# A change to a kernel

A Trainium2 kernel in raw Bass. Each change is traced through the code before it is run; then its result is given, and at the end why.

## The inputs

From the reference program:

~~~python
D_MODEL = 1024
BATCH = 1
SEQ = 1024
DEPTH = 1
DEC_BATCH = 8
DEC_SEQ = 8
PAST_LEN = 2048
PAGE_SIZE = 128
D_ATTN = D_MODEL // 2
D_CONV = D_MODEL - D_ATTN
HEAD_DIM = 64
N_HEADS = D_ATTN // HEAD_DIM
N_KV_HEADS = 2
KV_DIM = N_KV_HEADS * HEAD_DIM
WINDOW = 128
BLOCK = 128
CONV_WIDTH = 31
CONV_GROUPS = 8
MEM_LEN = 256
MEM_HEADS = 4
MEM_HEAD_DIM = D_MODEL // MEM_HEADS
N_GROUPS = 4
EXPERTS_PER_GROUP = 8
N_EXPERTS = N_GROUPS * EXPERTS_PER_GROUP
TOP_K = 2
D_EXPERT = D_MODEL // 4
D_IN = D_ATTN + 2 * KV_DIM + 2 * D_CONV
EPS = 1e-6
NEG_INF = -1e30
kernel_name = 'hymba_swa_conformer_hmoe_step'
~~~

The reference program's inputs, by name, type and shape:

~~~text
x_prompt: float32 [1, 1024, 1024]
x_sample: float32 [8, 8, 1024]
cache_swa_k: float32 [1, 8, 128, 2, 64]
cache_swa_v: float32 [1, 8, 128, 2, 64]
state_conv: float32 [1, 8, 30, 512]
cache_mem_k: float32 [1, 8, 256, 4, 256]
cache_mem_v: float32 [1, 8, 256, 4, 256]
mem_prompt: float32 [1, 256, 1024]
norm_mix_g: float32 [1, 1024]
w_in: float32 [1, 1024, 1792]
q_norm_g: float32 [1, 64]
k_norm_g: float32 [1, 64]
attn_sinks: float32 [1, 8]
conv_dw_w: float32 [1, 31, 512]
conv_dw_b: float32 [1, 512]
conv_ln_g: float32 [1, 512]
conv_ln_b: float32 [1, 512]
w_out: float32 [1, 1024, 1024]
norm_xa_g: float32 [1, 1024]
norm_mem_g: float32 [1, 1024]
w_mq: float32 [1, 1024, 1024]
w_mk: float32 [1, 1024, 1024]
w_mv: float32 [1, 1024, 1024]
mq_norm_g: float32 [1, 256]
mk_norm_g: float32 [1, 256]
w_mo: float32 [1, 1024, 1024]
norm_ffn_g: float32 [1, 1024]
w_router_group: float32 [1, 1024, 4]
b_router_group: float32 [1, 4]
w_router_expert: float32 [1, 1024, 32]
b_router_expert: float32 [1, 32]
w_exp_gate: float32 [1, 32, 1024, 256]
w_exp_up: float32 [1, 32, 1024, 256]
w_exp_down: float32 [1, 32, 256, 1024]
~~~

## The kernel

This version passes the check below. Parts that the changes do not touch are left out, as marked.

~~~python
import numpy as np
import concourse.bass as bass
from concourse import mybir
from contextlib import ExitStack
D = 1024
DC = D // 128
SEQ, DEC_B, DEC_T = 1024, 8, 8
NS = DEC_B * DEC_T
NTOK = SEQ + NS
HEADS, HD, KVH = 8, 64, 2
CONV, TAPS = 512, 31
CC = CONV // 128
# ... lines 13 to 15 left out
NG, EPG = 4, 8
NE, FE = 32, 256
# ... lines 18 to 23 stand in the diff
CONSTS = [("ident", 128), ("mean", 128), ("dist", 256), ("dist_s", 192), ("tri", 128), ("ones", 128),
          ("iota", 128), ("tri33", 33), ("tok", NT), ("thr", 8), ("o16", OVER)]
# ... lines 26 to 31 left out
def shape_constants():
    c = np.zeros((128, NCONST), np.float32)
    p = np.arange(128)
    def put(name, v):
        c[:v.shape[0], CAT[name][0]:CAT[name][1]] = v
# ... lines 37 to 44 left out
    put("dist_s", np.concatenate([np.where(dc < 128, dc, MASKED), np.where(same & (dn >= 0), dn, MASKED)], 1))
    put("tri", (p[:, None] < p[None, :]) * 1.0)
    put("ones", np.ones((128, 128)))
    put("iota", np.tile(p[None, :], (128, 1)))
    put("tri33", (np.arange(32)[:, None] < np.arange(33)[None, :]) * 1.0)
    tok = np.zeros((128, NT))
# ... lines 51 to 57 stand in the diff
def rows_of(s):
    return NS if s == 0 else 128
def build(nc, i, o):
    f32 = mybir.dt.float32
    i32 = mybir.dt.int32
# ... lines 63 to 66 left out
    with ctx:
        def sb(name, cols, dt=f32, rows=128):
            return ctx.enter_context(nc.sbuf_tensor(name, [rows, cols], dt))
        def sem(name):
            return ctx.enter_context(nc.semaphore(name))
        W = sb("W", 38912)
        RIN, ROUT, RMQ, RMO = 0, 14336, 22528, 30720
        G = sb("G", 12800)
# ... lines 75 to 79 left out
        sink8 = sb("sink8", 8)
        br_bc = sb("br_bc", 36)
        dwT = sb("dwT", CC * TAPS)
        LG = sb("LG", NT * 36)
# ... lines 84 to 90 stand in the diff
        st = sb("st", 96)
        def view(base, off, *dims):
            n = int(np.prod(dims))
            v = base[:, off:off + n]
            if len(dims) == 2:
                return v.rearrange("p (a b) -> p a b", a=dims[0])
            if len(dims) == 3:
                return v.rearrange("p (a b c) -> p a b c", a=dims[0], b=dims[1])
            if len(dims) == 4:
                return v.rearrange("p (a b c d) -> p a b c d", a=dims[0], b=dims[1], c=dims[2])
            return v
# ... lines 102 to 109 left out
        XR = [view(G, 4096 + 1024 * r, D) for r in range(4)]
# ... lines 111 to 119 left out
        S = view(W, RMO, HEADS, 256)
# ... lines 121 to 157 left out
        tri, ones, iota, tri33, tok, thr, o16 = (rc(n) for n in ("tri", "ones", "iota", "tri33", "tok", "thr", "o16"))
        _r = [512]
        def rt(*dims):
            v = view(G, _r[0], *dims)
            _r[0] += int(np.prod(dims))
            return v
        down8, R_M1, R_M2, RT9, R_T9, R_PG, R_E2 = rt(8), rt(NT), rt(NT), rt(NT), rt(NT), rt(NT), rt(NT)
        R_OG, R_K4, R_EG = rt(NT, NG), rt(NT, NG), rt(NT, NG)
        R_SEL, R_T8, R_K8, R_O1, R_O2 = (rt(NT, EPG) for _ in range(5))
        RO, RP3 = rt(2 * NT, NE), rt(2 * NT, NE)
        RM3, RA3 = rt(NT, NE), rt(NT, NE)
        RM, RA = RM3.rearrange("p t e -> p (t e)"), RA3.rearrange("p t e -> p (t e)")
# ... lines 170 to 176 stand in the diff
        ZG = [view(W, ROUT + 1024 * r, D) for r in range(2)]
        HG = [view(W, ROUT + 2048 + 1024 * r, DC, 128) for r in range(2)]
        YB = [view(W, ROUT + 4096 + 1024 * r, D) for r in range(2)]
# ... lines 180 to 188 stand in the diff
        z3_d = nc.dram_tensor("z3_scratch", [NTOK, D], f32).ap()
        y_d = nc.dram_tensor("y_scratch", [NSLOT * 128, D], f32).ap()
        xs_flat = i["x_sample"].rearrange("b t d -> (b t) d")
        xp_flat = i["x_prompt"].rearrange("b t d -> (b t) d")
        def tok_rows(t, s):
            return t[SEQ:NTOK, :] if s == 0 else t[(s - 1) * 128:s * 128, :]
        def x_rows(s):
# ... lines 196 to 198 left out
        def ring(name, n):
            return [sem(f"{name}{r}") for r in range(n)]
        M = {n: sem(n) for n in """c_in small_in wmk_in wmv_in win_in wout_in wmq_in wmo_in dist_in wr_in skv_in rconst_in
# ... lines 202 to 208 left out
            conv_tap halo ln1_done xc_ready ln_sq ln_diag ln3_done ln2_done lnr_ready ln_rs v_act ln_exp ct_ready wo_done x1_ready
# ... lines 210 to 217 stand in the diff
            "q2_ssq": ("qk_ssq", 2 + 2 * NT),
# ... lines 219 to 249 left out
            "r_ov": ("r_arg", 3),
# ... lines 251 to 266 stand in the diff
        for name, first in ALIAS.items():
            while first in ALIAS:
                first = ALIAS[first]
            M[name] = M[first]
# ... lines 271 to 277 stand in the diff
            return ap[:, None, :].to_broadcast([ap.shape[0], n, ap.shape[1]])
        def key_range(s):
            return (0, 192) if s == 0 else (128, 256) if s == 1 else (0, 256)
        def load_expert(eng, e, u, landed):
            if isinstance(e, int):
                g, up, dn = i["w_exp_gate"][0, e], i["w_exp_up"][0, e], i["w_exp_down"][0, e]
            else:
                g, up, dn = (i[n][0, bass.ds(e, 1)].rearrange("o a b -> (o a) b")
                             for n in ("w_exp_gate", "w_exp_up", "w_exp_down"))
            eng.dma_start(WGU[u][:, :, 0:FE], g.rearrange("(c p) n -> p c n", p=128)).then_inc(landed, 16)
            eng.dma_start(WGU[u][:, :, FE:2 * FE], up.rearrange("(c p) n -> p c n", p=128)).then_inc(landed, 16)
            eng.dma_start(WD[u], dn.rearrange("(c p) n -> p c n", p=128)).then_inc(landed, 16)
        def load_rows(eng, dst, src, landed):
# ... lines 291 to 300 stand in the diff
            kc = i["consts"]
# ... lines 302 to 312 left out
            for dst, name, n in ((GMK, "mk_norm_g", MHD), (gk_bc[:, :], "k_norm_g", HD), (sink_bc[:, :], "attn_sinks", HEADS),
                                 (br_bc[:, 0:NG], "b_router_group", NG), (br_bc[:, NG:36], "b_router_expert", NE)):
                sp.dma_start(dst, i[name].to_broadcast([128, n])).then_inc(M["small_in"], 16)
            mem = i["mem_prompt"][0]
            for m in range(2):
                sp.dma_start(XR[m], mem[m * 128:(m + 1) * 128, :]).then_inc(x_in[m], 16)
            load_rows(sp, w_mk, i["w_mk"][0], M["wmk_in"])
            load_rows(sp, w_mv, i["w_mv"][0], M["wmv_in"])
            for s in range(2):
                sp.dma_start(XR[s + 2][0:rows_of(s), :], x_rows(s)).then_inc(x_in[s + 2], 16)
# ... lines 323 to 331 left out
            sp.dma_start(DIST_S[0:NS, :], kc[0:NS, CAT["dist_s"][0]:CAT["dist_s"][1]]).then_inc(M["skv_in"], 16)
            sp.wait_ge(M["mv_done"], 4)
            wo = i["w_out"][0]
            for kv in range(2):
                sp.dma_start(w_out[64 * kv:64 * kv + 64, 0:4, :],
# ... lines 337 to 345 stand in the diff
            for it in range(NT + 2):
                s1, s3 = it, it - 2
                if s3 >= 0:
                    sp.wait_ge(M["x1_ready"], 2 * s3 + 2)
                    k = (s3 + 2) % 4
                    sp.dma_start(tok_rows(x1_d, s3), XR[k][0:rows_of(s3), :]).then_inc(x1_out[k], 16)
                if 2 <= it + 2 < NT:
# ... lines 353 to 357 left out
                    sp.dma_start(XR[k], x_rows(it + 2)).then_inc(x_in[k], 16)
# ... lines 359 to 383 left out
                if s3 == 6 or s3 == 7:
                    s = s3 - 6
                    sp.wait_ge(x1_out[s], 32)
                    sp.dma_start(XR[s][0:rows_of(s), :], tok_rows(x1_d, s)).then_inc(x1_in[s], 16)
# ... lines 388 to 393 left out
            for it in range(NT + 2):
                s1, s2, s3 = it, it - 1, it - 2
                if it == 0:
# ... lines 397 to 403 stand in the diff
                    if it + 2 == 3:
                        sp.wait_ge(x1_out[3], 32)
                    sp.dma_start(XR[k], tok_rows(x1_d, it + 2)).then_inc(x1_in[k], 16)
                if s2 == 0:
                    for b in range(2, DEC_B):
                        sp.wait_ge(M["mvb_used"], b - 1)
# ... lines 410 to 416 stand in the diff
                        load_expert(sp, e, e, wexp_in[e])
                if s1 == NT - 1:
                    sp.wait_ge(M["mq_done"], AFTER["mq_done"] + 2 * NT)
                    load_expert(sp, 2, 2, wexp_in[2])
            sp.wait_ge(M["mo_done"], AFTER["mo_done"] + 2 * NT)
            load_expert(sp, 3, 3, wexp_in[3])
# ... lines 423 to 462 stand in the diff
        def _(pool):
# ... lines 464 to 466 left out
            def rsqrt(src, dst, rs_sem, mul):
                pool.tensor_scalar(dst, src, mul, EPS, ALU.mult, ALU.add).then_inc(M["mean_eps"], 1)
# ... lines 469 to 471 left out
                pool.tensor_tensor(dst, dst, half, ALU.pow).then_inc(M[rs_sem], 1)
# ... lines 473 to 498 left out
            for it in range(NT + 2):
# ... lines 500 to 508 left out
                if s1 + 1 < NT:
# ... lines 510 to 553 stand in the diff
            pe.wait_ge(M["small_in"], 16 * 16)
# ... lines 555 to 875 left out
            def turn_rows(n, u, rows_in, count, banks=(0, 1)):
                pe.wait_ge(rows_in, count)
                for half in range(2):
                    for c in range(4):
                        k = 4 * half + c
                        mm = pe.transpose(B[half][:, c * 128:(c + 1) * 128], ZG[u][:, k * 128:(k + 1) * 128], ident)
                    yield mm
            def gate_up(u, par):
                for c in range(DC):
                    mm = pe.matmul(B[2 + par][:, :], HG[par][:, c, :], WGU[u][:, c, :], start=(c == 0), stop=(c == DC - 1))
                return mm
            def down(u, par):
                for half in range(2):
# ... lines 889 to 914 stand in the diff
                mm.then_inc(M["zt4_done"], 1)
            pe.wait_ge(M["hg_ready"], 2)
            pe.wait_ge(wexp_in[0], 48)
# ... lines 918 to 950 stand in the diff
            act.activation(cvec[:, 0:NV], B[6][:, 0:NV], ACT.Copy).then_inc(M["vec_ready"], 1)
            act.activation(view(dwT, 0, CC, TAPS), B[6][:, 64:192].rearrange("p (c t) -> p c t", c=CC)[:, :, 0:TAPS], ACT.Copy).then_inc(M["vec_ready"], 1)
# ... lines 953 to 974 left out
            for it in range(NT + 2):
                s1, s2, s3 = it, it - 1, it - 2
                if 0 <= s2 < NT:
# ... lines 978 to 981 left out
                    act.activation(QT[:, :, 0:n2], B[6][:, :].rearrange("p (j t) -> p j t", j=4)[:, :, 0:n2], ACT.Copy, scale=cvec[:, V_GQ:V_GQ + 1]).then_inc(M["qT_ready"], 1)
# ... lines 983 to 995 left out
                    act.activation(st[0:n2, 74:82], st[0:n2, 66:74], ACT.Exp).then_inc(M["s_exp"], 1)
                if 0 <= s3:
# ... lines 998 to 1002 left out
                    act.activation(TMP[:, 0:CC * n3], Y[s3].rearrange("p c t -> p (c t)"), ACT.Exp, scale=-1.0).then_inc(M["ln_exp"], 1)
                if s1 < NT:
# ... lines 1005 to 1010 left out
                    act.activation(U[0:n1, :], B[4][0:n1, :], ACT.Exp, scale=-1.0).then_inc(M["ub_exp"], 1)
# ... lines 1012 to 1059 left out
            for it in range(NT + 2):
                s1, s2, s3 = it, it - 1, it - 2
                if 0 <= s3:
                    n3 = rows_of(s3)
                    act.wait_ge(M["x2_ready"], AFTER["x2_ready"] + 2 * s3 + 2)
                    act.activation(SQ2[0:n3, :], XR[s3 % 4][0:n3, :], ACT.Square, accum_out=st[0:n3, 40:41]).then_inc(M["z3_sq"], 1)
# ... lines 1066 to 1096 left out
                if s1 + 1 < NT:
# ... lines 1098 to 1102 left out
                    act.activation(SQ3[0:rows_of(nxt), :], XR[nxt % 4][0:rows_of(nxt), :], ACT.Square,
                                   accum_out=st[0:rows_of(nxt), (nxt + NT + 2) % 2:(nxt + NT + 2) % 2 + 1]).then_inc(M["x_sq"], 1)
            act.wait_ge(M["r_arg"], 1)
# ... lines 1106 to 1136 stand in the diff
            steps = [0]
            def link(ins):
                steps[0] += 1
                ins.then_inc(M["dve"], 1)
                dve.wait_ge(M["dve"], steps[0])
# ... lines 1142 to 1159 left out
            for m in range(2):
# ... lines 1161 to 1167 left out
                dve.tensor_reduce(st[:, 4:8], Z.rearrange("p (h d) -> p h d", h=MH), X, ALU.add).then_inc(M["mk_ssq"], 1)
# ... lines 1169 to 1177 left out
                for half in range(2):
                    dve.tensor_tensor(MK_N[:, 2 * half:2 * half + 2, :], B[2 + half][:, :].rearrange("p (h d) -> p h d", h=2),
                                      bc(st[:, 8 + 2 * half:10 + 2 * half], MHD, 2), ALU.mult).then_inc(M["mk_normed"], 1)
                dve.wait_ge(M["mk_normed"], 2 * m + 2)
                dve.tensor_tensor(MK_N, MK_N, bc(GMK, MH, 1), ALU.mult).then_inc(M["mkn_ready"], 1)
                dve.wait_ge(M["mkt_done"], 2 * m + 2)
                dve.tensor_copy(MKT[:, 4:8, m * 128:(m + 1) * 128], B[7][:, :].rearrange("p (c t) -> p c t", c=4)).then_inc(M["mktD_ready"], 1)
            def conv_taps(s, k0, k1):
                n = rows_of(s)
                base = CC * TAPS * s
                for k in range(k0, k1):
# ... lines 1189 to 1196 left out
                    if tap == 0:
                        dve.tensor_scalar(y, src, w, cvec[:, V_DWB + c:V_DWB + c + 1], ALU.mult, ALU.add).then_inc(M["conv_tap"], 1)
                    else:
                        dve.wait_ge(M["conv_tap"], base + k - CC + 1)
# ... lines 1201 to 1339 left out
            for it in range(NT + 2):
# ... lines 1341 to 1366 left out
                if 0 <= s3:
# ... lines 1368 to 1372 left out
                    dve.tensor_scalar(Z3[0:n3, :], XR[s3 % 4][0:n3, :], st[0:n3, 41:42], None, ALU.mult).then_inc(M["z3_ready"], 1)
                if 0 <= s2 < NT:
# ... lines 1375 to 1386 left out
                    dve.tensor_tensor(S2[0:n2, :, :], S2[0:n2, :, :], bc(st[0:n2, 82:86], MEM, 2), ALU.mult).then_inc(M["p2_ready"], 1)
# ... lines 1388 to 1399 left out
                if 0 <= s3:
                    for half in range(2):
                        dve.wait_ge(M["z3t_done"], 2 * s3 + half + 1)
                        if s3:
                            dve.wait_ge(M["rt_done"], s3)
# ... lines 1405 to 1412 stand in the diff
                    if s1:
                        dve.wait_ge(M["q2_rs"], AFTER["q2_rs"] + s1)
                    dve.tensor_reduce(st[0:n1, 32:36], Z[0:n1, :].rearrange("p (h d) -> p h d", h=MH), X, ALU.add).then_inc(M["q2_ssq"], 1)
# ... lines 1416 to 1421 left out
                    for half in range(2):
                        dve.tensor_tensor(QN2[0:n1, 2 * half:2 * half + 2, :], B[4 + half][0:n1, :].rearrange("p (h d) -> p h d", h=2),
                                          bc(st[0:n1, 36 + 2 * half:38 + 2 * half], MHD, 2), ALU.mult).then_inc(M["q2n_ready"], 1)
                if 0 <= s2 < NT:
                    xr = XR[s2 % 4]
                    for k, half in enumerate((1, 0)):
                        dve.wait_ge(M["mo_done"], AFTER["mo_done"] + 2 * s2 + k + 1)
                        cols = slice(512 * half, 512 * half + 512)
                        dve.tensor_tensor(xr[0:n2, cols], B[2 + half][0:n2, :], xr[0:n2, cols], ALU.add).then_inc(M["x2_ready"], 1)
# ... lines 1431 to 1442 left out
            dve.tensor_tensor(R_EG, lgG, bc(R_M1, NG, 2), ALU.subtract).then_inc(M["r_arg"], 1)
# ... lines 1444 to 1456 left out
            dve.tensor_tensor(R_E2, R_M2, R_M1, ALU.subtract).then_inc(M["r_arg"], 1)
# ... lines 1458 to 1462 left out
            for k, oh in enumerate((R_O1, R_O2)):
                for g in range(NG):
                    dst = RO[:, k * NT:(k + 1) * NT, g * EPG:(g + 1) * EPG]
# ... lines 1466 to 1472 left out
            dve.tensor_tensor(RTOT, RA3[:, NT - 1, :], RM3[:, NT - 1, :], ALU.add).then_inc(M["r_mask"], 1)
# ... lines 1474 to 1477 left out
            dve.tensor_copy(ROV[0:32, :], R_CNT[0:32, 0:1].to_broadcast([32, 128])).then_inc(M["r_ov"], 1)
# ... lines 1479 to 1492 left out
            link(dve.tensor_scalar(R_BASE, R_BASE, float(NE - 1), None, ALU.add))
            link(dve.tensor_tensor(R_BASE, R_BASE, R_EXP, ALU.subtract))
            link(dve.tensor_scalar(R_FL, R_FL, 1.0, None, ALU.min))
# ... lines 1496 to 1502 stand in the diff
            a.then_inc(M["r_rows"], 1)
            link(dve.tensor_tensor(RE3, bc(o16, NE, 2), bc(RBASE[:, 1:33], OVER, 1), ALU.is_ge))
            link(dve.tensor_reduce(R_EID, RE3, X, ALU.add))
            link(dve.tensor_scalar(R_EID, R_EID, float(NE - 1), None, ALU.min))
# ... lines 1507 to 1568 stand in the diff
        "norm_ffn_g", "w_router_group", "b_router_group", "w_router_expert", "b_router_expert",
        "w_exp_gate", "w_exp_up", "w_exp_down"]
_OUTS = [("y_p", (1, SEQ, D)), ("y_s", (DEC_B, DEC_T, D)), ("swa_k_p", (1, 1, 128, KVH, HD)), ("swa_v_p", (1, 1, 128, KVH, HD)),
# ... lines 1572 to 1585 left out
    for name, shape in _OUTS:
# ... lines 1587 to 1590 left out
~~~

## The check

Each version is built for the chip and then run in the instruction-level simulator with its race detector on. The run must end, and the outputs must be finite and agree with the reference within bounds. A version can fail by a data race, a semaphore race, a deadlock, NaN or inf, wrong values, a read of memory that it has not written, or a refusal by the build. The simulator fills memory that was never written with NaN and refuses most reads of bytes that still belong to an earlier tile.

## Change 1, to the kernel above

~~~diff
--- before.py
+++ after.py
@@ -18,6 +18,10 @@
 NT = 9
 OVER = 16
 NSLOT = NE + OVER
+NB = NE + 1
+PASSES, PER_PASS = 4, 8
+CRING = 6
+PAD_TOK, PAD_ROW = 4096.0, 60000.0
 EPS = 1e-6
 MASKED = 1e30
 SCALE, MSCALE = HD ** -0.5, MHD ** -0.5
@@ -51,7 +55,7 @@
     tok[:NS, 0] = SEQ + t
     for s in range(1, NT):
         tok[:, s] = (s - 1) * 128 + p
-    put("tok", tok)
+    put("tok", tok - PAD_TOK)
     put("thr", np.tile(128.0 * np.arange(1, 9)[None, :], (128, 1)))
     put("o16", np.tile(np.arange(OVER)[None, :], (128, 1)))
     return c
@@ -84,7 +88,7 @@
         WR = sb("WR", DC * 36)
         gates = sb("gates", 2 * NT)
         idxs = sb("idxs", 4, i32)
-        slot_i = sb("slot_i", 2 * NT, i32)
+        rows_i = sb("rows_i", PASSES * 2 * NT, i32)
         idx_i = sb("idx_i", NSLOT, i32)
         eid_i = sb("eid_i", OVER + 1, i32)
         mhalf = sb("mhalf", 1)
@@ -170,7 +174,10 @@
         RTOT, R_CNT, R_GT, ROV, RBASE = rt(NE), rt(1), rt(8), rt(128), rt(33)
         R_RANK, R_EXP, R_BASE, R_FL, R_ROW = (rt(2 * NT) for _ in range(5))
         RG8, RE3, R_EID = rt(2 * NT, 8), rt(OVER, NE), rt(OVER)
+        R_GE, R_PM = rt(PASSES + 1, 2 * NT), rt(PASSES, 2 * NT)
+        assert _r[0] <= 4096
         RR, RQ = view(G, 9216, 2 * NT, 128), view(G, 11520, 2 * NT, NSLOT)
+        gm = dwT[:, 0:PASSES * 2 * NT]
         SLOT = [0, 6144, RMQ, RMO]
         WGU = [view(W, a, DC, 2 * FE) for a in SLOT]
         WD = [view(W, a + 4096, 2, D) for a in SLOT]
@@ -180,9 +187,8 @@
         EB = [view(W, ROUT + 6144 + 256 * r, FE) for r in range(2)]
         AB = [view(W, ROUT + 6656 + 256 * r, FE) for r in range(2)]
         AT = [view(W, ROUT + 7168 + 256 * r, 2, 128) for r in range(2)]
-        CX = [view(W, RIN + 1024 * r, D) for r in range(2)]
-        CY = [view(W, RIN + 2048 + 1024 * r, D) for r in range(4)]
-        CO = [view(W, RIN + 6144 + 1024 * r, D) for r in range(2)]
+        XS = [view(G, a, D) for a in (0, 1024, 2048, 3072, 8192)] + [XR[s % 4] for s in range(5, NT)]
+        CY = [view(W, a + 1024 * r, D) for a in (12288, 28672, 36864) for r in range(2)]
         B = [ctx.enter_context(nc.psum_tensor(f"bank{k}", [128, 512], f32)) for k in range(8)]
         x1_d = nc.dram_tensor("x1_scratch", [NTOK, D], f32).ap()
         x2_d = nc.dram_tensor("x2_scratch", [NTOK, D], f32).ap()
@@ -210,8 +216,8 @@
             mkb_used mvb_used
             z3_sq z3_rs z3_ready z3_out z3t_done h3_ready rt_done lg_ready
             r_arg r_exp ex_chain r_pref route_ready
-            idx_copied gather_go zt4_done hg_ready gu_done gu_exp ab_ready at_done at_ready dn_done yb_readyA yb_readyD
-            co_ready co_done dve""".split()}
+            idx_copied zt4_done hg_ready gu_done gu_exp ab_ready at_done at_ready dn_done yb_readyA yb_readyD
+            comb_ready cy_used xs_in y_done dve""".split()}
         AFTER, ALIAS = {}, {}
         for name, (first, count) in {
             "q2_sq": ("qk_sq", 4 + 2 * NT),
@@ -251,16 +257,15 @@
             "r_rows": ("r_arg", 4),
             "r_base": ("r_pref", 1),
             "r_table": ("r_pref", 2),
-            "over_t": ("zt4_done", 2 * NE),
-            "over_h": ("hg_ready", 2 * NE),
-            "over_gu": ("gu_done", NE),
-            "over_e": ("gu_exp", NE),
-            "over_at": ("at_done", NE),
-            "over_atr": ("at_ready", NE),
-            "over_dn": ("dn_done", 2 * NE),
-            "over_yA": ("yb_readyA", NE),
-            "over_yD": ("yb_readyD", NE),
-            "over_idx": ("idx_copied", NE // 4 - 1),
+            "over_t": ("zt4_done", 2 * NB),
+            "over_h": ("hg_ready", 2 * NB),
+            "over_gu": ("gu_done", NB),
+            "over_e": ("gu_exp", NB),
+            "over_at": ("at_done", NB),
+            "over_atr": ("at_ready", NB),
+            "over_dn": ("dn_done", 2 * NB),
+            "over_yA": ("yb_readyA", NB),
+            "over_yD": ("yb_readyD", NB),
         }.items():
             AFTER[name] = count
             ALIAS[name] = first
@@ -271,7 +276,10 @@
         x_in, x1_in, x1_out, x2_out = ring("x_in", 4), ring("x1_in", 4), ring("x1_out", 4), ring("x2_out", 4)
         mk_in, mv_in = ring("mkb_in", 2), ring("mvb_in", 2)
         wexp_in, zg_in, y_out = ring("wexp_in", 4), ring("zg_in", 2), ring("y_out", 2)
-        cx_in, cy_in, co_out = ring("cx_in", 2), ring("cy_in", 4), ring("co_out", 2)
+        cy_in = ring("cy_in", CRING)
+        def comb_at(n):
+            g, j = n // PER_PASS - 1, 3 * (n % PER_PASS - 2)
+            return [] if g < 0 or g >= PASSES - 1 or j < 0 else [2 * NT * g + j + c for c in range(3)]
         def bc(ap, n, axis):
             if axis == 2:
                 return ap[:, :, None].to_broadcast([ap.shape[0], ap.shape[1], n])
@@ -291,10 +299,6 @@
             rows = src.rearrange("(c p) n -> p c n", p=128)
             for c in range(0, DC, 2):
                 eng.dma_start(dst[:, c:c + 2, :], rows[:, c:c + 2, :]).then_inc(landed, 16)
-        def store_out(sp, s):
-            sp.wait_ge(M["co_ready"], s + 1)
-            dst = o["y_s"].rearrange("b t d -> (b t) d") if s == 0 else o["y_p"][0, (s - 1) * 128:s * 128, :]
-            sp.dma_start(dst, CO[s % 2][0:rows_of(s), :]).then_inc(co_out[s % 2], 16)
         block = ctx.enter_context(nc.Block())
         @block.sync
         def _(sp):
@@ -337,9 +341,6 @@
                              wo[256 * kv:256 * kv + 256, :].rearrange("(j p) n -> p j n", p=64)).then_inc(M["wout_in"], 16)
             sp.dma_start(w_out[:, 4:8, :], wo[512:1024, :].rearrange("(c p) n -> p c n", p=128)).then_inc(M["wout_in"], 16)
             sp.dma_start(DIST, kc[:, CAT["dist"][0]:CAT["dist"][1]]).then_inc(M["dist_in"], 16)
-            sp.wait_ge(M["dve"], 1)
-            zeros = LG[:, None, 0:256].to_broadcast([128, OVER * 4, 256])
-            sp.dma_start(y_d[NE * 128:, :].rearrange("(p n) (q d) -> p (n q) d", p=128, d=256), zeros).then_inc(M["moved_out"], 16)
             sp.dma_start(o["swa_k_s"][0, :, 0:128 - DEC_T], i["cache_swa_k"][0, :, DEC_T:128]).then_inc(M["moved_out"], 16)
             sp.dma_start(o["swa_v_s"][0, :, 0:128 - DEC_T], i["cache_swa_v"][0, :, DEC_T:128]).then_inc(M["moved_out"], 16)
             sp.dma_start(o["conv_s"][0, :, 0:PAST - DEC_T], i["state_conv"][0, :, DEC_T:PAST]).then_inc(M["moved_out"], 16)
@@ -397,7 +398,8 @@
                     sp.wait_ge(x1_out[2], 48)
                 if s3 >= 0:
                     sp.wait_ge(M["z3_ready"], s3 + 1)
-                    sp.wait_ge(x2_out[s3 % 4], 16 * (s3 // 4 + 1))
+                    if s3 <= 4:
+                        sp.wait_ge(x2_out[s3 % 4], 16 * (s3 // 4 + 1))
                     sp.dma_start(tok_rows(z3_d, s3), Z3[0:rows_of(s3), :]).then_inc(M["z3_out"], 16)
                 if 2 <= it + 2 < NT:
                     k = (it + 2) % 4
@@ -410,7 +412,8 @@
                         sp.dma_start(MVB[b % 2], i["cache_mem_v"][0, b].rearrange("(h p) e d -> p h (e d)", p=128)).then_inc(mv_in[b % 2], 16)
                 if 0 <= s2 < NT:
                     sp.wait_ge(M["x2_ready"], AFTER["x2_ready"] + 2 * s2 + 2)
-                    sp.dma_start(tok_rows(x2_d, s2), XR[s2 % 4][0:rows_of(s2), :]).then_inc(x2_out[s2 % 4], 16)
+                    if s2 <= 4:
+                        sp.dma_start(tok_rows(x2_d, s2), XR[s2 % 4][0:rows_of(s2), :]).then_inc(x2_out[s2 % 4], 16)
                 if s2 == 2:
                     sp.wait_ge(M["mvb_used"], DEC_B)
                     for e in range(2):
@@ -423,40 +426,34 @@
             r0 = CAT["tri"][0]
             sp.wait_ge(M["x2_ready"], AFTER["x2_ready"] + 2 * NT)
             sp.dma_start(RC, kc[:, r0:NCONST]).then_inc(M["rconst_in"], 16)
-            def store_y(n, u):
+            def store_y(n):
                 sp.wait_ge(M["yb_readyA"], n + 1)
                 sp.wait_ge(M["yb_readyD"], n + 1)
-                if isinstance(n, int):
-                    dst = y_d[n * 128:(n + 1) * 128, :]
-                else:
-                    dst = y_d[bass.ds(n * 128, 128), :]
-                sp.dma_start(dst, YB[u % 2]).then_inc(y_out[u % 2], 16)
-            with sp.Fori(0, NE // 4 - 1) as it:
-                for u in range(4):
-                    store_y(it * 4 + u, u)
-                    load_expert(sp, it * 4 + (u + 4), u, wexp_in[u])
-            for u in range(4):
-                store_y(NE - 4 + u, u)
-            sp.wait_ge(M["dn_done"], 2 * NE)
-            sp.wait_ge(M["moved_out"], 64)
+                sp.dma_start(y_d[n * 128:(n + 1) * 128, :], YB[n % 2]).then_inc(y_out[n % 2], 16)
+            sp.wait_ge(M["route_ready"], 1)
+            for s in range(5):
+                sp.dma_start(XS[s][0:rows_of(s), :], tok_rows(x2_d, s)).then_inc(M["xs_in"], 16)
+            for n in range(NB):
+                store_y(n)
+                if n + 4 < NE:
+                    load_expert(sp, n + 4, n % 4, wexp_in[n % 4])
+                elif n + 4 == NE:
+                    first = sp.value_load(eid_i[0:1, 0:1], min_val=0, max_val=NE - 1)
+                    load_expert(sp, first, 0, wexp_in[0])
             total = sp.value_load(eid_i[0:1, OVER:OVER + 1], min_val=0, max_val=OVER)
-            with sp.Fori(0, OVER) as n:
+            with sp.Fori(1, OVER) as n:
                 with sp.If(total > n):
                     e = sp.value_load(eid_i[0:1, bass.ds(n, 1)], min_val=0, max_val=NE - 1)
                     load_expert(sp, e, 0, wexp_in[0])
-                    sp.wait_ge(M["over_yA"], AFTER["over_yA"] + n + 1)
-                    sp.wait_ge(M["over_yD"], AFTER["over_yD"] + n + 1)
+                    sp.wait_ge(M["over_yA"], AFTER["over_yA"] + n)
+                    sp.wait_ge(M["over_yD"], AFTER["over_yD"] + n)
                     sp.dma_start(y_d[bass.ds(n * 128 + NE * 128, 128), :], YB[0]).then_inc(y_out[0], 16)
             for s in range(NT):
-                if s >= 2:
-                    sp.wait_ge(M["co_ready"], s - 1)
-                sp.dma_start(CX[s % 2][0:rows_of(s), :], tok_rows(x2_d, s)).then_inc(cx_in[s % 2], 16)
-                if s >= 1:
-                    store_out(sp, s - 1)
-            store_out(sp, NT - 1)
-            sp.wait_ge(co_out[0], 16 * ((NT + 1) // 2))
-            sp.wait_ge(co_out[1], 16 * (NT // 2))
-            sp.wait_ge(M["moved_out"], 64)
+                sp.wait_ge(M["cy_used"], 2 * NT * (PASSES - 1) + 2 * s + 2)
+                dst = o["y_s"].rearrange("b t d -> (b t) d") if s == 0 else o["y_p"][0, (s - 1) * 128:s * 128, :]
+                sp.dma_start(dst, XS[s][0:rows_of(s), :]).then_inc(M["y_done"], 16)
+            sp.wait_ge(M["y_done"], 16 * NT)
+            sp.wait_ge(M["moved_out"], 48)
             sp.wait_ge(M["kvu_out"], 16 * (3 * DEC_B + 3))
             sp.wait_ge(M["mem_out"], 64)
         @block.gpsimd
@@ -510,44 +507,46 @@
                     norm_x(s1 + NT + 3, rows_of(s1 + 1))
             def gather(col, landed, buf):
                 pool.indirect_dma_start(out=buf, out_offset=None, in_=z3_d,
-                                        in_offset=bass.IndirectOffsetOnAxis(ap=col, axis=0)).then_inc(landed, 16)
+                                        in_offset=bass.IndirectOffsetOnAxis(ap=col, axis=0),
+                                        bounds_check=NTOK - 1, oob_is_err=False).then_inc(landed, 16)
+            def gather_y(q):
+                g, s, k = q // (2 * NT), q % (2 * NT) // 2, q % 2
+                at = 2 * NT * g + k * NT + s
+                if q >= CRING:
+                    pool.wait_ge(M["cy_used"], q - CRING + 1)
+                pool.indirect_dma_start(out=CY[q % CRING][0:rows_of(s), :], out_offset=None, in_=y_d,
+                                        in_offset=bass.IndirectOffsetOnAxis(ap=rows_i[0:rows_of(s), at:at + 1], axis=0),
+                                        bounds_check=NSLOT * 128 - 1, oob_is_err=False).then_inc(cy_in[q % CRING], 16)
             pool.wait_ge(M["route_ready"], 1)
             pool.wait_ge(M["z3_out"], 16 * NT)
             for n in range(2):
                 gather(idx_i[:, n:n + 1], zg_in[n], ZG[n])
-            with pool.Fori(0, NE // 4 - 1) as it:
-                pool.wait_ge(zg_in[0], it * 32 + 16)
-                pool.wait_ge(zg_in[1], it * 32 + 16)
-                pool.tensor_copy(idxs[:, :], idx_i[:, bass.ds(it * 4 + 2, 4)]).then_inc(M["idx_copied"], 1)
-                pool.wait_ge(M["idx_copied"], it + 1)
-                for u in range(4):
-                    pool.wait_ge(M["zt4_done"], it * 8 + (2 * u + 2))
-                    pool.sem_inc(M["gather_go"], 1)
-                    gather(idxs[:, u:u + 1], zg_in[u % 2], ZG[u % 2])
-            for n in range(NE - 2, NE):
-                pool.wait_ge(M["zt4_done"], 2 * (n - 1))
-                gather(idx_i[:, n:n + 1], zg_in[n % 2], ZG[n % 2])
-            pool.wait_ge(zg_in[0], 16 * NE // 2)
-            pool.wait_ge(zg_in[1], 16 * NE // 2)
-            pool.wait_ge(M["zt4_done"], 2 * NE)
+            for n in range(NB - 2):
+                pool.wait_ge(M["zt4_done"], 2 * n + 2)
+                gather(idx_i[:, n + 2:n + 3], zg_in[n % 2], ZG[n % 2])
+                for q in comb_at(n):
+                    if q % (2 * NT) == 0:
+                        g = q // (2 * NT)
+                        pool.wait_ge(M["comb_ready"], 1)
+                        for p in range(2):
+                            pool.wait_ge(y_out[p], 16 * (PER_PASS // 2) * (g + 1))
+                    gather_y(q)
+            for n in range(NB - 2, NE):
+                for q in comb_at(n):
+                    gather_y(q)
+            pool.wait_ge(zg_in[0], 16 * (NE // 2 + 1))
+            pool.wait_ge(M["zt4_done"], 2 * NB)
             total = pool.value_load(eid_i[0:1, OVER:OVER + 1], min_val=0, max_val=OVER)
-            with pool.Fori(0, OVER) as n:
+            with pool.Fori(1, OVER) as n:
                 with pool.If(total > n):
-                    pool.tensor_copy(idxs[:, 0:1], idx_i[:, bass.ds(n + NE, 1)]).then_inc(M["over_idx"], 1)
-                    pool.wait_ge(M["over_idx"], AFTER["over_idx"] + n + 1)
-                    pool.sem_inc(M["gather_go"], 1)
+                    pool.tensor_copy(idxs[:, 0:1], idx_i[:, bass.ds(n + NE, 1)]).then_inc(M["idx_copied"], 1)
+                    pool.wait_ge(M["idx_copied"], n)
                     gather(idxs[:, 0:1], zg_in[0], ZG[0])
                     pool.wait_ge(y_out[0], n * 16 + (8 * NE + 16))
-            pool.wait_ge(y_out[0], 16 * NE // 2)
-            pool.wait_ge(y_out[1], 16 * NE // 2)
-            for s in range(NT):
-                if s >= 2:
-                    pool.wait_ge(M["co_ready"], s - 1)
-                for c in range(2):
-                    k = 2 * (s % 2) + c
-                    col = slot_i[0:rows_of(s), c * NT + s:c * NT + s + 1]
-                    pool.indirect_dma_start(out=CY[k][0:rows_of(s), :], out_offset=None, in_=y_d,
-                                            in_offset=bass.IndirectOffsetOnAxis(ap=col, axis=0)).then_inc(cy_in[k], 16)
+            pool.wait_ge(y_out[0], 16 * (NE // 2 + 1))
+            pool.wait_ge(y_out[1], 16 * (NE // 2))
+            for q in range(2 * NT * (PASSES - 1), 2 * NT * PASSES):
+                gather_y(q)
         @block.tensor
         def _(pe):
             pe.wait_ge(M["c_in"], 16)
@@ -889,26 +888,26 @@
                     for c in range(2):
                         mm = pe.matmul(B[6 + half][:, :], AT[par][:, c, :], WD[u][:, c, 512 * half:512 * half + 512], start=(c == 0), stop=(c == 1))
                     yield mm
-            def expert_step(n, u, more1, more2, first=False):
-                p = u % 2
-                if more1:
+            def expert_step(n):
+                p = n % 2
+                if n + 1 < NB:
                     pe.wait_ge(M["hg_ready"], n * 2 + 4)
-                    pe.wait_ge(wexp_in[(u + 1) % 4], ((n + 1) // 4 + 1) * 48 if isinstance(n, int) else (n - u + (4 if u == 3 else 0)) * 12 + 48)
-                    if not first:
+                    pe.wait_ge(wexp_in[(n + 1) % 4], ((n + 1) // 4 + 1) * 48)
+                    if n:
                         pe.wait_ge(M["ab_ready"], n)
-                    gate_up((u + 1) % 4, 1 - p).then_inc(M["gu_done"], 1)
-                if more2:
-                    for mm in turn_rows(n, p, zg_in[p], (n // 2 + 2) * 16 if isinstance(n, int) else (n - u) * 8 + (u // 2 + 2) * 16):
+                    gate_up((n + 1) % 4, 1 - p).then_inc(M["gu_done"], 1)
+                if n + 2 < NB:
+                    for mm in turn_rows(n, p, zg_in[p], (n // 2 + 2) * 16):
                         mm.then_inc(M["zt4_done"], 1)
                 pe.wait_ge(M["ab_ready"], n + 1)
                 for c in range(2):
                     mm = pe.transpose(B[4 + p][:, c * 128:(c + 1) * 128], AB[p][:, c * 128:(c + 1) * 128], ident)
                 mm.then_inc(M["at_done"], 1)
                 pe.wait_ge(M["at_ready"], n + 1)
-                if not first:
+                if n:
                     pe.wait_ge(M["yb_readyA"], n)
                     pe.wait_ge(M["yb_readyD"], n)
-                for mm in down(u, p):
+                for mm in down(n % 4, p):
                     mm.then_inc(M["dn_done"], 1)
             pe.wait_ge(M["route_ready"], 1)
             for mm in turn_rows(0, 0, zg_in[0], 16):
@@ -918,33 +917,27 @@
             gate_up(0, 0).then_inc(M["gu_done"], 1)
             for mm in turn_rows(1, 1, zg_in[1], 16):
                 mm.then_inc(M["zt4_done"], 1)
-            for u in range(4):
-                expert_step(u, u, True, True, first=(u == 0))
-            with pe.Fori(1, NE // 4 - 1) as it:
-                for u in range(4):
-                    expert_step(it * 4 + u, u, True, True)
-            for u in range(4):
-                n = NE - 4 + u
-                expert_step(n, u, n + 1 < NE, n + 2 < NE)
-            pe.wait_ge(M["yb_readyA"], NE)
-            pe.wait_ge(M["yb_readyD"], NE)
+            for n in range(NB):
+                expert_step(n)
+            pe.wait_ge(M["yb_readyA"], NB)
+            pe.wait_ge(M["yb_readyD"], NB)
             total = pe.value_load(eid_i[0:1, OVER:OVER + 1], min_val=0, max_val=OVER)
-            with pe.Fori(0, OVER) as n:
+            with pe.Fori(1, OVER) as n:
                 with pe.If(total > n):
                     for mm in turn_rows(0, 0, zg_in[0], n * 16 + (8 * NE + 16)):
                         mm.then_inc(M["over_t"], 1)
-                    pe.wait_ge(M["over_h"], AFTER["over_h"] + n * 2 + 2)
+                    pe.wait_ge(M["over_h"], AFTER["over_h"] + n * 2)
                     pe.wait_ge(wexp_in[0], n * 48 + (12 * NE + 48))
                     gate_up(0, 0).then_inc(M["over_gu"], 1)
-                    pe.wait_ge(M["ab_ready"], n + (NE + 1))
+                    pe.wait_ge(M["ab_ready"], n + NB)
                     for c in range(2):
                         mm = pe.transpose(B[4][:, c * 128:(c + 1) * 128], AB[0][:, c * 128:(c + 1) * 128], ident)
                     mm.then_inc(M["over_at"], 1)
-                    pe.wait_ge(M["over_atr"], AFTER["over_atr"] + n + 1)
+                    pe.wait_ge(M["over_atr"], AFTER["over_atr"] + n)
                     for mm in down(0, 0):
                         mm.then_inc(M["over_dn"], 1)
-                    pe.wait_ge(M["over_yA"], AFTER["over_yA"] + n + 1)
-                    pe.wait_ge(M["over_yD"], AFTER["over_yD"] + n + 1)
+                    pe.wait_ge(M["over_yA"], AFTER["over_yA"] + n)
+                    pe.wait_ge(M["over_yD"], AFTER["over_yD"] + n)
         @block.scalar
         def _(act):
             act.wait_ge(M["vec_tdone"], 1)
@@ -1106,31 +1099,27 @@
             act.activation(R_EG, R_EG, ACT.Exp).then_inc(M["r_exp"], 1)
             act.wait_ge(M["r_arg"], 2)
             act.activation(R_E2, R_E2, ACT.Exp).then_inc(M["r_exp"], 1)
-            def expert_step(n, u, first):
-                p = u % 2
+            def expert_step(n):
+                p = n % 2
                 act.wait_ge(M["gu_done"], n + 1)
-                act.activation(EB[p], B[2 + p][:, 0:FE], ACT.Exp, scale=-1.0).then_inc(M["gu_exp"], 1)
+                act.activation(EB[p], B[2 + p][:, 0:FE], ACT.Silu).then_inc(M["gu_exp"], 1)
                 act.wait_ge(M["at_done"], n + 1)
                 act.activation(AT[p], B[4 + p][:, 0:256].rearrange("p (c t) -> p c t", c=2), ACT.Copy).then_inc(M["at_ready"], 1)
-                if not first:
-                    act.wait_ge(y_out[p], (n // 2) * 16 if isinstance(n, int) else (n - u) * 8 + (u // 2) * 16)
+                if n >= 2:
+                    act.wait_ge(y_out[p], (n // 2) * 16)
                 act.wait_ge(M["dn_done"], n * 2 + 1)
                 act.activation(YB[p][:, 0:512], B[6][:, :], ACT.Copy).then_inc(M["yb_readyA"], 1)
-            for u in range(4):
-                expert_step(u, u, u < 2)
-            with act.Fori(1, NE // 4) as it:
-                for u in range(4):
-                    expert_step(it * 4 + u, u, False)
-            act.wait_ge(y_out[0], 16 * NE // 2)
+            for n in range(NB):
+                expert_step(n)
             total = act.value_load(eid_i[0:1, OVER:OVER + 1], min_val=0, max_val=OVER)
-            with act.Fori(0, OVER) as n:
+            with act.Fori(1, OVER) as n:
                 with act.If(total > n):
-                    act.wait_ge(M["over_gu"], AFTER["over_gu"] + n + 1)
-                    act.activation(EB[0], B[2][:, 0:FE], ACT.Exp, scale=-1.0).then_inc(M["over_e"], 1)
-                    act.wait_ge(M["over_at"], AFTER["over_at"] + n + 1)
+                    act.wait_ge(M["over_gu"], AFTER["over_gu"] + n)
+                    act.activation(EB[0], B[2][:, 0:FE], ACT.Silu).then_inc(M["over_e"], 1)
+                    act.wait_ge(M["over_at"], AFTER["over_at"] + n)
                     act.activation(AT[0], B[4][:, 0:256].rearrange("p (c t) -> p c t", c=2), ACT.Copy).then_inc(M["over_atr"], 1)
                     act.wait_ge(y_out[0], n * 16 + 8 * NE)
-                    act.wait_ge(M["over_dn"], AFTER["over_dn"] + n * 2 + 1)
+                    act.wait_ge(M["over_dn"], AFTER["over_dn"] + n * 2 - 1)
                     act.activation(YB[0][:, 0:512], B[6][:, :], ACT.Copy).then_inc(M["over_yA"], 1)
         @block.vector
         def _(dve):
@@ -1405,8 +1394,6 @@
                         src = B[half][:, :].rearrange("p (c t) -> p c t", c=4)[:, :, 0:n3]
                         dve.tensor_tensor(H3[:, 4 * half:4 * half + 4, 0:n3], src, gain(V_FFN + 4 * half, 4, n3), ALU.mult).then_inc(M["h3_ready"], 1)
                     dve.wait_ge(M["rt_done"], s3 + 1)
-                    if s3 == 0:
-                        dve.wait_ge(M["moved_out"], 64)
                     dve.tensor_tensor(LG[0:n3, 36 * s3:36 * s3 + 36], B[2][0:n3, 0:36], br_bc[0:n3, :], ALU.add).then_inc(M["lg_ready"], 1)
                 if s1 < NT:
                     dve.wait_ge(M["q2_sq"], AFTER["q2_sq"] + 2 * s1 + 2)
@@ -1496,7 +1483,6 @@
             link(dve.tensor_tensor(R_BASE, R_BASE, R_FL, ALU.mult))
             link(dve.tensor_tensor(R_EXP, R_EXP, R_BASE, ALU.add))
             link(dve.scalar_tensor_tensor(R_RANK, R_EXP, 128.0, R_ROW, ALU.mult, ALU.add))
-            link(dve.tensor_copy(slot_i[:, :], R_RANK))
             for k in range(2 * NT):
                 dve.tensor_scalar(RR[:, k, :], iota, R_ROW[:, k:k + 1], None, ALU.is_equal)
                 a = dve.tensor_scalar(RQ[:, k, :], iota[:, 0:NSLOT], R_EXP[:, k:k + 1], tok[:, k % NT:k % NT + 1], ALU.is_equal, ALU.mult)
@@ -1507,62 +1493,63 @@
             link(dve.tensor_copy(eid_i[:, 0:OVER], R_EID))
             link(dve.tensor_copy(eid_i[:, OVER:OVER + 1], RBASE[:, 32:33]))
             dve.wait_ge(M["r_table"], AFTER["r_table"] + 1)
-            dve.tensor_copy(idx_i[:, :], B[2][:, 0:NSLOT]).then_inc(M["route_ready"], 1)
+            dve.tensor_scalar(idx_i[:, :], B[2][:, 0:NSLOT], PAD_TOK, None, ALU.add).then_inc(M["route_ready"], 1)
+            link(dve.memset(R_GE[:, 0, :], 1.0))
+            link(dve.memset(R_GE[:, PASSES, :], 0.0))
+            for g in range(1, PASSES):
+                link(dve.tensor_scalar(R_GE[:, g, :], R_RANK, float(PER_PASS * 128 * g), None, ALU.is_ge))
+            link(dve.tensor_tensor(R_PM, R_GE[:, 0:PASSES, :], R_GE[:, 1:PASSES + 1, :], ALU.subtract))
+            link(dve.tensor_tensor(view(gm, 0, PASSES, 2 * NT), R_PM, bc(gates[:, :], PASSES, 1), ALU.mult))
+            link(dve.tensor_scalar(R_RANK, R_RANK, -PAD_ROW, None, ALU.add))
+            link(dve.tensor_tensor(R_PM, R_PM, bc(R_RANK, PASSES, 1), ALU.mult))
+            dve.tensor_scalar(view(rows_i, 0, PASSES, 2 * NT), R_PM, PAD_ROW, None, ALU.add).then_inc(M["comb_ready"], 1)
             def take_rows(banks, buf, done, count, ready):
                 for half in range(2):
                     dve.wait_ge(done, count + half)
                     dve.tensor_tensor(buf[:, 4 * half:4 * half + 4, :], B[half][:, :].rearrange("p (c t) -> p c t", c=4), gain(V_FFN + 4 * half, 4), ALU.mult).then_inc(ready, 1)
-            def activate(p, e, a, sems, base):
-                dve.tensor_scalar(e, e, 1.0, None, ALU.add).then_inc(sems, 1)
-                dve.wait_ge(sems, base + 1)
-                dve.reciprocal(e, e).then_inc(sems, 1)
-                dve.wait_ge(sems, base + 2)
-                dve.tensor_tensor(e, B[2 + p][:, 0:FE], e, ALU.mult).then_inc(sems, 1)
-                dve.wait_ge(sems, base + 3)
+            def activate(p, e, a):
                 return dve.tensor_tensor(a, B[2 + p][:, FE:2 * FE], e, ALU.mult)
-            def expert_step(n, u, first, more1, more2):
-                p = u % 2
+            def combine(q):
+                g, s, k = q // (2 * NT), q % (2 * NT) // 2, q % 2
+                n = rows_of(s)
+                at = 2 * NT * g + k * NT + s
+                dve.wait_ge(cy_in[q % CRING], 16 * (q // CRING + 1))
+                if q:
+                    dve.wait_ge(M["cy_used"], q)
+                dve.scalar_tensor_tensor(XS[s][0:n, :], CY[q % CRING][0:n, :], gm[0:n, at:at + 1], XS[s][0:n, :],
+                                         ALU.mult, ALU.add).then_inc(M["cy_used"], 1)
+            def expert_step(n):
+                p = n % 2
                 dve.wait_ge(M["gu_exp"], n + 1)
-                if not first:
+                if n >= 2:
                     dve.wait_ge(M["at_done"], n - 1)
-                activate(p, EB[p], AB[p], M["ex_chain"], n * 3).then_inc(M["ab_ready"], 1)
-                if more2:
+                activate(p, EB[p], AB[p]).then_inc(M["ab_ready"], 1)
+                for q in comb_at(n):
+                    if q == 0:
+                        dve.wait_ge(M["comb_ready"], 1)
+                        dve.wait_ge(M["xs_in"], 80)
+                    combine(q)
+                if n + 2 < NB:
                     take_rows(None, HG[p], M["zt4_done"], n * 2 + 5, M["hg_ready"])
-                if not first:
-                    dve.wait_ge(y_out[p], (n // 2) * 16 if isinstance(n, int) else (n - u) * 8 + (u // 2) * 16)
+                if n >= 2:
+                    dve.wait_ge(y_out[p], (n // 2) * 16)
                 dve.wait_ge(M["dn_done"], n * 2 + 2)
                 dve.tensor_copy(YB[p][:, 512:1024], B[7][:, :]).then_inc(M["yb_readyD"], 1)
             take_rows(None, HG[0], M["zt4_done"], 1, M["hg_ready"])
             take_rows(None, HG[1], M["zt4_done"], 3, M["hg_ready"])
-            for u in range(4):
-                expert_step(u, u, u < 2, True, True)
-            with dve.Fori(1, NE // 4 - 1) as it:
-                for u in range(4):
-                    expert_step(it * 4 + u, u, False, True, True)
-            for u in range(4):
-                n = NE - 4 + u
-                expert_step(n, u, False, n + 1 < NE, n + 2 < NE)
-            dve.wait_ge(y_out[0], 16 * NE // 2)
+            for n in range(NB):
+                expert_step(n)
             total = dve.value_load(eid_i[0:1, OVER:OVER + 1], min_val=0, max_val=OVER)
-            with dve.Fori(0, OVER) as n:
+            with dve.Fori(1, OVER) as n:
                 with dve.If(total > n):
-                    take_rows(None, HG[0], M["over_t"], n * 2 + (2 * NE + 1), M["over_h"])
-                    dve.wait_ge(M["over_e"], AFTER["over_e"] + n + 1)
-                    activate(0, EB[0], AB[0], M["ex_chain"], n * 3 + 3 * NE).then_inc(M["ab_ready"], 1)
+                    take_rows(None, HG[0], M["over_t"], n * 2 + (2 * NB - 1), M["over_h"])
+                    dve.wait_ge(M["over_e"], AFTER["over_e"] + n)
+                    activate(0, EB[0], AB[0]).then_inc(M["ab_ready"], 1)
                     dve.wait_ge(y_out[0], n * 16 + 8 * NE)
-                    dve.wait_ge(M["over_dn"], AFTER["over_dn"] + n * 2 + 2)
+                    dve.wait_ge(M["over_dn"], AFTER["over_dn"] + n * 2)
                     dve.tensor_copy(YB[0][:, 512:1024], B[7][:, :]).then_inc(M["over_yD"], 1)
-            for s in range(NT):
-                n = rows_of(s)
-                k = s % 2
-                dve.wait_ge(cx_in[k], 16 * (s // 2 + 1))
-                dve.wait_ge(cy_in[2 * k], 16 * (s // 2 + 1))
-                if s >= 2:
-                    dve.wait_ge(co_out[k], 16 * (s // 2))
-                dve.scalar_tensor_tensor(CO[k][0:n, :], CY[2 * k][0:n, :], gates[0:n, s:s + 1], CX[k][0:n, :], ALU.mult, ALU.add).then_inc(M["co_done"], 1)
-                dve.wait_ge(M["co_done"], s + 1)
-                dve.wait_ge(cy_in[2 * k + 1], 16 * (s // 2 + 1))
-                dve.scalar_tensor_tensor(CO[k][0:n, :], CY[2 * k + 1][0:n, :], gates[0:n, NT + s:NT + s + 1], CO[k][0:n, :], ALU.mult, ALU.add).then_inc(M["co_ready"], 1)
+            for q in range(2 * NT * (PASSES - 1), 2 * NT * PASSES):
+                combine(q)
 _INS = ["x_prompt", "x_sample", "cache_swa_k", "cache_swa_v", "state_conv", "cache_mem_k", "cache_mem_v", "mem_prompt",
         "norm_mix_g", "w_in", "q_norm_g", "k_norm_g", "attn_sinks", "conv_dw_w", "conv_dw_b", "conv_ln_g", "conv_ln_b", "w_out",
         "norm_xa_g", "norm_mem_g", "w_mq", "w_mk", "w_mv", "mq_norm_g", "mk_norm_g", "w_mo",
~~~

### Trace

1. Hunks in order.
- Constants: NB=33, PASSES=4, PER_PASS=8, CRING=6, PAD_TOK, PAD_ROW; `tok` shifted by -4096.
- `slot_i` [18] becomes `rows_i` [72].
- `rt` area in `G` gains `R_GE` (5×18) and `R_PM` (4×18); `gm` aliases `dwT`.
- `CX`, `CO` go; `XS` sits on `G` and `XR`; `CY` becomes six buffers in `W`.
- Semaphores: `gather_go`, `co_*` go; `comb_ready`, `cy_used`, `xs_in`, `y_done` come; over aliases count from NB; `cy_in` has six; `comb_at` is added.
- SP: zero fill of y_d goes, x2 stored for s≤4 only, loops unrolled, XS loads added, outputs stored from XS.
- Pool: gathers bounded, `gather_y` interleaved.
- PE: unrolled to 33 steps. ACT: Silu. DVE: pass masks, `combine`.

2. Counts of the removed zero fill. It gave one of four `moved_out` increments of 16. The three remaining moves give 48, and the final wait is now 48. The LG wait on 64 and the SP wait on 64 are removed with it.

3. `rt` space. It starts at 512. `down8` and six NT: 8+54=62. Three NT×4: 170. Five NT×8: 530. `RO`, `RP3`: 1682. `RM3`, `RA3`: 2258. `RTOT`, `R_CNT`, `R_GT`, `ROV`, `RBASE` (32+1+8+128+33=202): 2460. Five of 18: 2550. `RG8` 144, `RE3` 512, `R_EID` 16: 3222. `R_GE` 90: 3312. `R_PM` 72: 3384. The end is 3896, so `assert _r[0] <= 4096` holds. In columns of G: `R_RANK` is 2972 to 2990, `R_GE` 3734 to 3824, `R_PM` 3824 to 3896.

4. `XS = [view(G, a, D) for a in (0, 1024, 2048, 3072, 8192)]`. XS[2] covers G columns 2048 to 3072 and XS[3] covers 3072 to 4096. So `R_RANK` lies inside XS[2], and `R_GE` and `R_PM` lie inside XS[3]. Is the load of XS held until the router scratch is dead?

5. The loader on SP:
`sp.wait_ge(M["route_ready"], 1)`, then `sp.dma_start(XS[s][0:rows_of(s), :], tok_rows(x2_d, s)).then_inc(M["xs_in"], 16)` for s=0 to 4. Nothing else is waited on between. The first `store_y` comes later in SP's order and could hold only what follows.

6. The incrementer on DVE: `dve.tensor_scalar(idx_i[:, :], B[2][:, 0:NSLOT], PAD_TOK, None, ALU.add).then_inc(M["route_ready"], 1)`. After that line DVE runs:
- `memset(R_GE[:, 0, :], 1.0)` and the memset of plane 4;
- three `tensor_scalar(R_GE[:, g, :], R_RANK, ...)` for g=1, 2, 3;
- the subtract into `R_PM`, the product into `gm`;
- `R_RANK` rewritten in place, `R_PM` rewritten, and `rows_i` from `R_PM`, which alone raises `comb_ready`.
All of these touch columns of step 4 after `route_ready` reached 1. The `link` waits order DVE with itself only; SP never waits for `dve` or `comb_ready` here.

7. Could the overlap be harmless by partitions? XS[2] is s=2, `rows_of` is 128, so all partitions are written; XS[3] likewise. The DVE instructions use all partitions too. Could the DMA be held by its slow start? That is timing and not an order; the Trainium skill's overview says engines run in parallel and synchronize only through semaphores. So the DMA write of XS[2] and the DVE reads and writes of `R_RANK`, and the DMA write of XS[3] and the DVE accesses of `R_GE` and `R_PM`, have nothing between them. If the data landed early, row indices and gates masks would be wrong; if late, DVE's writes might damage x2. Either way the detector has an unordered pair on every schedule.

8. Does the reader side repair it? DVE waits `comb_ready` and `xs_in` 80 before the first `combine`, at n=10. That orders the combine after the load, and does nothing for the scratch.

9. Remaining places, `comb_at`: n=10 gives g=0, j=0, q 0 to 2; n=15 gives 15 to 17; n=18 starts q=18; n=31 ends at 53; n=32 gives g=3, empty. The tail takes q 54 to 71. Output wait for s=0 is 54+2=56, the two combines of s=0. Consistent.

10. Gather ring: q=6 at n=12 needs `cy_used` 1, raised by DVE at n=10, which needs q=0, gathered after `y_out` 64 on each parity, that is experts 0 to 7. Pool at n=10 needs `zt4_done` 22, turned in PE step 8. No cycle appears.

11. Skipped rows: `CY` keeps stale bytes of `W`. Columns 12288 to 14336 follow SLOT[1], which ends at 12288; 28672 follows SLOT[2]; 36864 follows SLOT[3]. They sit in regions formerly holding input weights, with `gm` zero for such rows. The lines laying those weights out are partly left out, so finiteness is likely and not fully shown. ZG's stale rows lie where `w_out` was loaded in full by the printed lines; what used those columns later stands in left-out lines.

12. Weight reload: `load_expert(sp, n + 4, n % 4, ...)` follows `store_y(n)`, which waits for both halves of YB copied, thus after down n. At n=28 `eid_i` is read after `route_ready`, behind the linked copies. `load_expert` for slot 32 brings `wexp_in[0]` to 9×48, matching step 31's wait of (32//4+1)*48=432.

13. Padding rows of `tok` column 0 are now -4096 rather than 0; whether the table matmul excludes partitions 64 to 127 stands in left-out PE and DVE lines, so it stays open. Silu is a listed function and `activate` multiplies it by up, which equals the former chain.

14. Weighing: the XS loads against the router scratch form an unordered pair that no schedule orders, and it is met early, right after routing. The open points of steps 11 and 13 are only possible and show later in values. The forecast is a data race reported in SBUF between SP's DMA into XS[2] or XS[3] and DVE's work on `R_RANK`, `R_GE` and `R_PM`.

Verdict before the run: it fails with a data race (chance of passing: 4 in 100).

### Result

The version failed with a data race.

~~~text
RaceCondition: Single-core race (core 0)
WRITE(G) without proper synchronization with prior op READ(G) which is DVE instruction #1907, but this WRITE is only synchronized with DVE instructions through #1902. The current op is SDMA packets on HWDGE queue of SP (qSPDynamicHW) engines 0,1,2,3,4,5,6,7,8,9,10,11,12,13,14,15 (#152 on engine 0).
Prior Instruction I-9994 : DVE TensorScalarPtr wait:S[dve]>=208 out=[dt.float32@G_set+3788:[[12800, 128], [1, 18]]] in=[dt.float32@G_set+2972:[[12800, 128], [1, 18]], 3072] op0=AluOpType.is_ge reverse0=False op1=AluOpType.bypass reverse1=False apply_transpose=False is_tensor_scalar_addr=False is_scalar_tensor_tensor=False is_tensor_tensor_scan=False negate_second_output=False  update:S[dve]++1
Current Instruction I-278 :  SP DMACopy out=[dt.float32@G_set+2048:[[12800, 128], [1, 1024]]] in=[dt.float32@x2_scratch_set+131072:[[1024, 128], [1, 1024]]] queue=qSPDynamicHW mode=Copy oob_is_err=True cce_op=AluOpType.bypass single_packet=False ant_dge_precooked=True  update:S[xs_in]+=16
~~~

## Trying a fix

Steps 5 and 6 found this. SP's x2_scratch load writes XS[2] at G+2048; DVE #1907, the g=3 `is_ge`, reads `R_RANK` at G+2972 and writes `R_GE` plane 3 at G+3788. Ordering through #1902 fits `route_ready`, five instructions earlier. SP must wait for `comb_ready`.

~~~diff
--- before.py
+++ after.py
@@ -432,4 +432,5 @@
                 sp.dma_start(y_d[n * 128:(n + 1) * 128, :], YB[n % 2]).then_inc(y_out[n % 2], 16)
             sp.wait_ge(M["route_ready"], 1)
+            sp.wait_ge(M["comb_ready"], 1)
             for s in range(5):
                 sp.dma_start(XS[s][0:rows_of(s), :], tok_rows(x2_d, s)).then_inc(M["xs_in"], 16)
~~~

`comb_ready` is raised by the last scratch reader, and `link` orders the earlier mask instructions before it, so all five loads follow the scratch. DVE needs nothing from SP in that stretch, so no cycle arises, and the one increment suits the count of 1. Still open are earlier users of G columns 8192 to 9216 under XS[4], the -4096 padding rows of `tok`, and stale bytes in `CY`; these rest on left-out lines, but a pass is likelier than not. Chance of passing: 72 in 100.

The patched version gave wrong values.

~~~text
output 0 (1, 1024, 1024): relative error 5.080e-05 (under 2e-2 is asked for); farthest at (0, 273, 353): -13.797383308410645 for -13.771106719970703
output 1 (8, 8, 1024): relative error 6.501e-02 (under 2e-2 is asked for); farthest at (2, 6, 148): -0.13483786582946777 for 34.117191314697266
output 2 (1, 1, 128, 2, 64): relative error 5.853e-07 (under 2e-2 is asked for); farthest at (0, 0, 96, 0, 24): -18.36095428466797 for -18.360933303833008
output 3 (1, 1, 128, 2, 64): relative error 6.347e-07 (under 2e-2 is asked for); farthest at (0, 0, 64, 1, 46): 9.989297866821289 for 9.9893159866333
output 4 (1, 1, 30, 512): relative error 9.624e-07 (under 2e-2 is asked for); farthest at (0, 0, 15, 334): -4.336223125457764 for -4.336197853088379
output 5 (1, 1, 256, 4, 256): relative error 6.031e-07 (under 2e-2 is asked for); farthest at (0, 0, 80, 1, 214): 19.32284164428711 for 19.322872161865234
[cut]
~~~

### A second try, on top of the first

The race is gone, so the first cause held; a second fault that it hid now shows. Output 0 passes at 5.080e-05, but output 1 has 6.501e-02, farthest at (2, 6, 148). The message is cut after output 5. Only the sample tile, `tok` column 0, has padding: partitions 64 to 127. Those entries were 0, so `RQ`, a match times `tok`, added nothing to the index table wherever padding matched. `put("tok", tok - PAD_TOK)` makes them -4096. Padding likely keeps a match with a real slot, by left-out routing lines; each then takes 4096 off that slot's sum, `PAD_TOK` is added back once, the index falls below 0 and the bounded gather brings no right row. A repair can give padding weight 0 after the shift. Setting it at the constant leaves real tokens' entries unchanged and needs no new instruction.

~~~diff
--- before.py
+++ after.py
@@ -56,4 +56,5 @@
     for s in range(1, NT):
         tok[:, s] = (s - 1) * 128 + p
+    tok[NS:, 0] = PAD_TOK
     put("tok", tok - PAD_TOK)
     put("thr", np.tile(128.0 * np.arange(1, 9)[None, :], (128, 1)))
~~~

Partitions 64 to 127 of column 0 become 4096 - 4096 = 0, so a padding match adds nothing, as before the change. Real entries stay shifted, and an empty slot still gives 4096, beyond `NTOK - 1`, so it is skipped. No semaphore, count or space changes, and the race detector found nothing in the last run. The remaining risk is that the wrong sample rows have another source, but only that tile has padding, which fits the message well. Chance of passing: 90 in 100.

The patched version passed the check.

The run confirms that -4096 in the padding of `tok` column 0 spoiled the sample rows, and that 0 cures it; it was not run on a chip. That padding matched a slot was a guess at left-out lines; the two runs support it, but do not name the slot. The shifted table and the bounded gathers stay. The first patch also holds XS[0], XS[1] and XS[4], though the traced scratch accesses after `route_ready` lie under XS[2] and XS[3].

## Why change 1 failed

Engines are ordered only by semaphores, and unsynchronized access to the same memory is a real hazard, as the Trainium skill's overview says. An increment on a compute instruction covers the compute instructions before it on its engine, and `route_ready` is raised before the last uses of the router scratch. The earlier kernel had no XS load; its `CX` lay in `W`. A chip is exposed too: a DMA landing early would replace ranks still to be read.

The second fault is one of arithmetic. A table built by a sum of matches times `tok` may be shifted only if every entry that should add nothing still adds 0, either because it matches no slot or because its weight is 0. Before the change, the padding's 0 protected the sum.

The trace in hindsight. Steps 3 to 6 decided the race: the scratch sum, the XS overlap and the early `route_ready`. The combine indices, 432 and 56 also hold when recounted. Step 7 has the late case wrong: if the data land after all of DVE's accesses, nothing is spoiled. The x2 rows are damaged when the data land before a DVE write to the same columns. The unordered pair stands either way.

Step 13 left the padding of `tok` column 0 open, and step 14 weighed it as only possible. The run after the first patch failed in the sample output, and setting that padding to 0 was the one further edit before the pass, so the point was a real fault.

Step 11 rested on left-out lines, and placed `w_out` under `ZG` without its definition printed. The patched version shows no NaN from those stale rows under the check.

The trace did not examine `gather_y` reading `y_d` while SP stores later experts. A row outside the pass gets index 60000 and is skipped, and Pool waits on `y_out` for the pass's own tiles. The patched version passed with this unchanged.

To carry over. When a DMA is newly aimed at memory that aliases scratch, list every use of the bytes it writes that the awaited semaphore does not already order before it. Order the DMA after all of those uses, on whichever engines they run. When a table is shifted by a constant, check that its padding still adds nothing.
